# A change to a kernel

A Trainium2 kernel in raw Bass. Each change is traced through the code before it is run; then its result is given, and at the end why.

## The inputs

From the reference program:

~~~python
D_MODEL = 1024
BATCH = 1
SEQ = 256
DEPTH = 1
BLOCK = 128
EPS = 1e-6
MLA_HEADS = 8
MLA_NOPE = 64
MLA_ROPE = 32
MLA_V = 64
MLA_KV_RANK = 256
ROPE_THETA = 10000.0
DIL_PATTERNS = ((128, 1), (512, 4), (2048, 16))
N_DIL_GROUPS = 3
DIL_HEADS = 8
DIL_HEAD_DIM = 64
N_EXPERT_GROUPS = 4
EXPERTS_PER_GROUP = 8
N_EXPERTS = N_EXPERT_GROUPS * EXPERTS_PER_GROUP
TOP_K_EXPERT = 2
D_FF_EXPERT = 256
MLA_Q_COLS = MLA_HEADS * (MLA_NOPE + MLA_ROPE)
DIL_COLS = 3 * N_DIL_GROUPS * DIL_HEADS * DIL_HEAD_DIM
GATE_COLS = 2 * D_MODEL
IN_COLS = MLA_Q_COLS + MLA_KV_RANK + MLA_ROPE + DIL_COLS + GATE_COLS
DEPTH_2 = 2
HEAD_DIM = 128
MOBA_HEADS = 4
RET_HEADS = 4
MOBA_BLOCK = 256
MOBA_TOPK = 3
MOBA_QCHUNK = 32
RET_CHUNK = 128
CONV_WIDTH = 3
PEER_HEADS = 8
PEER_NKEYS = 128
PEER_NEXPERTS = PEER_NKEYS * PEER_NKEYS
PEER_TOPK = 16
PEER_DKEY = 256
PEER_TOKCHUNK = 128
N_EVEN = (DEPTH_2 + 1) // 2
N_ODD = DEPTH_2 // 2
MOBA_W = MOBA_HEADS * HEAD_DIM
RET_W = RET_HEADS * HEAD_DIM
def setup_inputs(seed=0):
    out = dict(first_inputs(seed))
    for name, value in second_inputs(seed + 1).items():
        if name != "x":
            out[name + "_2"] = value
    return out
def setup_inputs(seed=0):
    import zlib
    import numpy as np
    out = dict(_drawn_inputs(seed))
    spreads = {}
    factors = {'b_gate': 8.0,
     'q_norm_mla': 5.386,
     'k_norm_mla': 4.509,
     'q_norm_dil': 8.0,
     'b_router_group': 24.736,
     'b_router_expert': 3.621,
     'norm_ffn_2': 5.43,
     'final_norm_2': 8.004}
    for name, (base, spread) in spreads.items():
        noise = np.random.default_rng([zlib.crc32(name.encode()), seed]).standard_normal(out[name].shape)
        drawn = base * np.exp(spread * noise) if base else spread * noise
        out[name] = jnp.asarray(drawn.astype(out[name].dtype))
    for name, factor in factors.items():
        out[name] = (out[name] * factor).astype(out[name].dtype)
    return out
~~~

## The kernel

This version passes the check below. Parts that the changes do not touch are left out, as marked.

~~~python
from contextlib import ExitStack
import numpy as np
import concourse.bass as bass
from concourse import mybir
P = 128
F32 = mybir.dt.float32
I32 = mybir.dt.int32
U32 = mybir.dt.uint32
ALU = mybir.AluOpType
ACT = mybir.ActivationFunctionType
X = mybir.AxisListType.X
EPS = 1e-6
NEG = -1e30
T = 256
D = 1024
# ... lines 16 to 20 left out
H = 64
NX = 11
NTILE = 16
NOVER = 4
NT = NTILE + NOVER
NONE = 4095.0
# ... lines 27 to 29 left out
        self.sem, self.n, self.now, self.plan = sem, 0, {}, None
    def up(self, *names, by=1):
        self.n += by
        for name in names:
            self.now[name] = self.n
        return by
    def mark(self, name):
        self.now[name] = self.n
    def at(self, name):
        return self.now.get(name, 1) if self.plan is None else self.plan[name]
# ... lines 40 to 63 left out
def build(nc, a, out):
    ctx = ExitStack()
    with ctx:
# ... lines 67 to 72 left out
        def table(missing):
            tables.append(Table(missing))
            return tables[-1]
        pe, ve, ac, po = signal("s_pe_done"), signal("s_dve_done"), signal("s_act_done"), signal("s_pool_done")
        landed = [signal(f"s_slot_landed{i}") for i in range(NSLOT + NX)]
        got = {}
        def fetched(name):
            if name not in got:
                got[name] = signal("s_got_" + name)
            return got[name]
        slot_of, spent = table(0), table((pe.sem, 1))
        emptied = table((ve.sem, 1))
        x = sb("x", [P, 2, D])
        xn = sb("xn", [P, 2, D])
        hT = sb("hT", [P, 8, T])
# ... lines 88 to 95 left out
        banks = ctx.enter_context(nc.psum_tensor("banks", [P, 8, 512], F32))
# ... lines 97 to 139 left out
        bank_of = table(0)
# ... lines 141 to 147 left out
        ssn = {n: sm(2) for n in norms}
# ... lines 149 to 180 left out
        rb = sm(36)
        rw = sm(8, 36)
        iota32, ids, iota128, ones, tri, tri32 = sm(36), sm(4), sm(P), sm(P), sm(P), sm(32)
        i32 = iota32[:, 0:32]
# ... lines 185 to 202 left out
        def chain(e, s):
            if s.n:
                e.wait_ge(s.sem, s.n)
# ... lines 206 to 285 left out
        def gain_fetch(e, n):
            g = fetched("gain_" + n)
            e.dma_start(gain[:, gain_of[n], :], row(gain_src[n], D)).then_inc(g.sem, g.up("all", by=16))
        def act_square(e, n, c):
            e.activation(xn[:, c, :], x[:, c, :], ACT.Square,
                         accum_out=ssn[n][:, c:c + 1]).then_inc(ac.sem, ac.up(("sq", n, c)))
        def dve_mean(e, s, m, name):
            e.tensor_scalar(s, s, 1.0 / m, EPS, ALU.mult, ALU.add).then_inc(ve.sem, ve.up(name))
# ... lines 294 to 298 left out
        def dve_norm(e, n, c):
            e.wait_ge(ac.sem, ac.at(("sq", n, c)))
            dve_mean(e, ssn[n][:, c:c + 1], D, ("ms", n, c))
            dve_normed(e, n, c)
        def dve_normed(e, n, c):
            g = fetched("gain_" + n)
            e.wait_ge(g.sem, g.at("all"))
            e.wait_ge(po.sem, po.at(("ms", n, c)))
            e.scalar_tensor_tensor(xn[:, c, :], x[:, c, :], ssn[n][:, c:c + 1], gain[:, gain_of[n], :],
                                   ALU.mult, ALU.mult).then_inc(ve.sem, ve.up(("xn", n, c)))
# ... lines 309 to 315 left out
        def await_hT(e, n, c):
            e.wait_ge(ac.sem, ac.at(("hT", n, c, 0)))
            e.wait_ge(ve.sem, ve.at(("hT", n, c, 4)))
# ... lines 319 to 356 left out
        def dve_residual(e, n, mid0, mid1):
            def add(c, c0):
                name = ("res" + n, c0, "c", c)
                v = x[:, c, c0:c0 + 512]
                e.wait_ge(pe.sem, pe.at(name))
                e.tensor_tensor(v, v, banks[:, bank_of[name], :], ALU.add).then_inc(ve.sem, ve.up(name))
                emptied[name] = (ve.sem, ve.n)
            add(0, 0)
            add(0, 512)
# ... lines 366 to 375 stand in the diff
            free(e)
            act_square(e, n, 0)
            act_turned_chunk(e, n, 0)
# ... lines 379 to 388 left out
        def nothing(*args):
# ... lines 390 to 436 left out
        def dve_attend(e, tag, jobs, fills, fill, norm):
            E, _ = attend_at[tag]
            for n in range(len(jobs) + 2):
                if n < len(jobs):
# ... lines 441 to 452 left out
                    e.tensor_reduce(mx[:, i, 0:1], E[:, i, 0:wide], X, ALU.max).then_inc(ve.sem, ve.up())
# ... lines 454 to 478 left out
        def dve_normalise(e, tag, c, n, dst, h, dh):
# ... lines 480 to 482 left out
            e.reciprocal(rden[:, 0:h], den[:, 8 * c:8 * c + h]).then_inc(ve.sem, ve.up())
            e.wait_ge(pe.sem, pe.at((tag, "v", n)))
            e.wait_ge(ve.sem, ve.n)
            e.tensor_tensor(dst.rearrange("p (h n) -> p h n", h=h),
                            banks[:, bank_of[name], 0:h * dh].rearrange("p (h n) -> p h n", h=h),
                            rden[:, 0:h].unsqueeze(2).to_broadcast([P, h, dh]), ALU.mult).then_inc(ve.sem, ve.up(name))
# ... lines 489 to 545 left out
        def dve_pairs(e, tag, jobs, among):
            E = E_of[tag]
            n_ = len(jobs) // 2
            def softmax(n):
# ... lines 550 to 563 left out
                e.tensor_reduce(mx[:, i, 0:1], E[i][:, 0:at_], X, ALU.max).then_inc(ve.sem, ve.up())
# ... lines 565 to 567 left out
            def inverse(c):
# ... lines 569 to 572 left out
                e.reciprocal(rden, den[:, 8 * c:8 * c + 8]).then_inc(ve.sem, ve.up())
                e.wait_ge(ve.sem, ve.n)
                e.tensor_copy(rden64_of[tag].rearrange("p (h n) -> p h n", h=8),
                              rden.unsqueeze(2).to_broadcast([P, 8, H])).then_inc(ve.sem, ve.up((tag, "rden", c)))
# ... lines 577 to 702 left out
        def tensor_first(e):
            e.wait_ge(fetched("ident").sem, fetched("ident").at("all"))
# ... lines 705 to 709 left out
            await_hT(e, "attn", 0)
# ... lines 711 to 713 left out
            await_hT(e, "attn", 1)
# ... lines 715 to 774 left out
        def dve_headnorm(e, tag, v, ss, g, n):
            h = v.shape[1]
            sq = scratch[:, 0:h * n].rearrange("p (h n) -> p h n", h=h)
            e.wait_ge(ac.sem, ac.at(("hsq", tag)))
            e.tensor_reduce(ss, sq, X, ALU.add).then_inc(ve.sem, ve.up())
# ... lines 780 to 782 left out
            e.tensor_tensor(v, v, ss.unsqueeze(2).to_broadcast([P, h, n]), ALU.mult).then_inc(ve.sem, ve.up())
            e.wait_ge(ve.sem, ve.n)
            e.tensor_tensor(v, v, g, ALU.mult).then_inc(ve.sem, ve.up())
        def dve_rope(e, v, c_, s_, half, tmp, name):
# ... lines 787 to 797 left out
            e.tensor_tensor(a1, u[0], u[1], ALU.subtract).then_inc(ve.sem, ve.up())
            e.tensor_tensor(a2, u[2], u[3], ALU.add).then_inc(ve.sem, ve.up(name))
        def angles(e):
            MAGIC = 12582912.0
            C1, C2, C3 = 6.28125, 0.0019350051879882812, 3.0199157663448e-7
            e.wait_ge(fetched("pos").sem, fetched("pos").at("all"))
            e.tensor_copy(posf, pos_i[:, :]).then_inc(ve.sem, ve.up())
            e.wait_ge(fetched("freq").sem, fetched("freq").at("all"))
# ... lines 806 to 810 left out
            e.tensor_scalar(kk_, ang, float(1 / (2 * np.pi)), None, ALU.mult).then_inc(ve.sem, ve.up())
# ... lines 812 to 814 left out
            e.tensor_scalar(kk_, kk_, MAGIC, None, ALU.subtract).then_inc(ve.sem, ve.up())
# ... lines 816 to 825 left out
        def vector_first(e):
# ... lines 827 to 836 left out
            e.wait_ge(fetched("nckv").sem, fetched("nckv").at("all"))
# ... lines 838 to 842 left out
            e.wait_ge(fetched("qn_mla").sem, fetched("qn_mla").at("all"))
# ... lines 844 to 848 left out
            e.wait_ge(fetched("kn_mla").sem, fetched("kn_mla").at("all"))
            e.wait_ge(ac.sem, ac.at(("ukv", 512, 1)))
            e.wait_ge(ac.sem, ac.at(("in", 1024, 0)))
            for c in range(2):
                e.tensor_copy(K[:, c, :, 0:64], kv4[:, c, :, 0:64]).then_inc(ve.sem, ve.up())
                e.tensor_copy(K[:, c, :, 64:96],
                              Pj[:, c, 1024:1056].unsqueeze(1).to_broadcast([P, 8, 32])).then_inc(ve.sem, ve.up(("K", c)))
# ... lines 856 to 860 left out
            e.wait_ge(fetched("causal").sem, fetched("causal").at("all"))
            def sums(g):
                for i in range(4 * g, 4 * g + 4):
                    sq = scratch[:, 512 * (i % 2):512 * (i % 2) + 512].rearrange("p (h n) -> p h n", h=8)
                    e.wait_ge(ac.sem, ac.at(("dsq", i)))
                    e.tensor_reduce(ssd[:, 8 * i:8 * i + 8], sq, X, ALU.add).then_inc(ve.sem, ve.up(("dred", i)))
                e.wait_ge(ve.sem, ve.n)
                dve_mean(e, ssd[:, 32 * g:32 * g + 32], 64, ("dms", g))
            def scale_heads(items):
                e.wait_ge(fetched("qn_dil").sem, fetched("qn_dil").at("all"))
                e.wait_ge(fetched("kn_dil").sem, fetched("kn_dil").at("all"))
# ... lines 872 to 891 left out
            e.wait_ge(fetched("band").sem, fetched("band").at("all"))
# ... lines 893 to 916 left out
        def scalar_first(e):
            gain_fetch(e, "attn")
            for c in range(2):
                e.wait_ge(fetched(f"x{c}").sem, fetched(f"x{c}").at("all"))
# ... lines 921 to 926 left out
                            row(a[src].rearrange("l g d -> (l g d)"), 192)).then_inc(g.sem, g.up("all", by=16))
# ... lines 928 to 934 left out
            e.wait_ge(pe.sem, pe.at(("hT", "attn", 1, 4)))
# ... lines 936 to 969 left out
            def among_mla(e, i):
                fill(e, MLA_FILL[i])
                if i in (0, 4, 8):
                    for i_ in range(i, i + 4):
                        g, c, w, _ = DIL[i_]
                        lo = dil_cols(g, w)
                        sq = scratch[:, 512 * (i_ % 2):512 * (i_ % 2) + 512].rearrange("p (h n) -> p h n", h=8)
# ... lines 977 to 999 left out
        def gpsimd_first(e):
# ... lines 1001 to 1004 left out
            e.wait_ge(fetched("x1").sem, fetched("x1").at("all"))
            def bring(name, dst, src):
                g = fetched(name)
                e.dma_start(dst, src).then_inc(g.sem, g.up("all", by=16))
# ... lines 1009 to 1021 left out
            e.memset(ones, 1.0).then_inc(po.sem, po.up("ones"))
# ... lines 1023 to 1028 left out
            e.iota(ids.rearrange("p (c k) -> p c k", c=2), [[2 * P, 2], [1, 2]], base=0, channel_multiplier=2,
                   allow_small_or_imprecise_dtypes=True).then_inc(po.sem, po.up())
            e.wait_ge(po.sem, po.n)
            e.tensor_scalar(ids, ids, -NONE, None, ALU.add).then_inc(po.sem, po.up("ids"))
# ... lines 1033 to 1038 left out
        at = [0]
        def place(n):
            v = arena[:, at[0]:at[0] + n]
            at[0] += n
            assert at[0] <= AR
            return v
        lg = place(72).rearrange("p (c n) -> p c n", c=2)
        oh = place(128).rearrange("p (c k n) -> p c k n", c=2, k=2)
        Ms = place(64).rearrange("p (c n) -> p c n", c=2)
        g8s, s8s, v8s, w8s, w1s = [[place(8) for _ in range(2)] for _ in range(5)]
# ... lines 1049 to 1059 stand in the diff
        tab_r = place(NT).bitcast(U32)
        tab_g = place(NT).bitcast(U32)
        both = place(5 * D)
        xg = both[:, 0:3 * D].rearrange("p (i d) -> p i d", i=3)
        gT = both[:, 3 * D:5 * D].rearrange("p (i k t) -> p i k t", i=2, k=8)
        yb = both[:, 0:4 * D].rearrange("p (c k d) -> p c k d", c=2, k=2)
        he = place(512).rearrange("p (i n) -> p i n", i=2)
        heT = place(512).rearrange("p (i f t) -> p i f t", i=2, f=2)
        ys = place(2 * D).rearrange("p (i d) -> p i d", i=2)
        more = place((NX - 2) * 2048).rearrange("p (i n) -> p i n", i=NX - 2)
        homes = [ring[:, i, :] for i in range(NSLOT)] + [more[:, i, :] for i in range(NX - 2)]
        homes += [xflat, hT[:, :, :].rearrange("p k t -> p (k t)")]
        h_rows = nc.dram_tensor("h_rows", [T, D], F32).ap()
        y_rows = nc.dram_tensor("y_rows", [2 * T, D], F32).ap()
        xg_in = [signal(f"s_xg_landed{i}") for i in range(3)]
        ys_out = [signal(f"s_ys_stored{i}") for i in range(2)]
        xg_in2 = [signal(f"s_xg2_landed{i}") for i in range(3)]
        ys_out2 = [signal(f"s_ys2_stored{i}") for i in range(2)]
# ... lines 1078 to 1081 left out
        def sp_expert(e, n, h, part, second):
# ... lines 1083 to 1086 left out
            elif s == NSLOT + NX - 2:
                e.wait_ge(fetched("h_rows").sem, fetched("h_rows").at("all"))
                e.wait_ge(pe.sem, pe.at(("lg", 1)))
            if n < NTILE:
                src = w_x[n + NTILE * h, part]
# ... lines 1092 to 1096 left out
        def sp_tiles(e, lo, hi):
            second = {}
            def fetch(n, parts_):
                if n >= NTILE and n not in second:
                    o = n - NTILE
                    second[n] = [e.value_load(eo_u[0:1, o + NOVER * h:o + NOVER * h + 1], min_val=0, max_val=31)
                                 for h in range(2)]
                for part in parts_:
                    for h in range(2):
                        sp_expert(e, n, h, part, second.get(n))
            fetch(lo, (0, 1))
            for n in range(lo, hi):
# ... lines 1109 to 1115 stand in the diff
                e.wait_ge(s.sem, s.at(("xg", n)))
                for k in (0, 4):
                    turn(e, ("gT", n, k), [xg[:, i, (k + r) * P:(k + r + 1) * P] for r in range(4)])
            def weights(n, part, m):
# ... lines 1120 to 1125 left out
            def up(n):
                b, before = rings.take(("up", n), hold=True)
                e.wait_ge(ac.sem, ac.at(("gT", n, 0)))
                e.wait_ge(ve.sem, ve.at(("gT", n, 4)))
                if before is not None:
                    e.wait_ge(*emptied[before])
                for part in range(2):
                    wt = weights(n, part, 4)
                    for k in range(4):
                        for h in range(2):
                            r = e.matmul(banks[H * h:H * h + H, b, :], gT[:, n % 2, 4 * part + k, H * h:H * h + H],
                                         wt[h][:, k, :], start=(part == 0 and k == 0), stop=(part == 1 and k == 3))
                    r.then_inc(pe.sem, pe.up(("up", n)))
                    for h in range(2):
                        used(("x", n, h, part))
# ... lines 1141 to 1143 left out
            def down(n):
                e.wait_ge(ac.sem, ac.at(("heT", n)))
                wt = weights(n, 2, 2)
                for hf in range(2):
# ... lines 1148 to 1150 left out
                    for f in range(2):
                        for h in range(2):
                            r = e.matmul(banks[H * h:H * h + H, b, :], heT[:, n % 2, f, H * h:H * h + H],
# ... lines 1154 to 1161 left out
            for n in range(lo, hi):
                if n + 2 < hi:
                    turn_rows(n + 2)
                turn_he(n)
                if n + 1 < hi:
# ... lines 1167 to 1172 stand in the diff
                    e.wait_ge(pe.sem, pe.at(("up", n - 2)))
                act_unload(e, ("gT", n, 0), gT[:, n % 2, 0:4, :], turned(("gT", n, 0), P, 4))
            def up(n):
                e.wait_ge(pe.sem, pe.at(("up", n)))
                if n - 2 >= lo:
                    e.wait_ge(pe.sem, pe.at(("heT", n - 2)))
                e.activation(he[:, n % 2, :], banks[:, bank_of[("up", n)], 0:256],
                             ACT.Silu).then_inc(ac.sem, ac.up(("silu", n)))
# ... lines 1181 to 1183 left out
            for n in range(lo, hi):
                if n + 2 < hi:
# ... lines 1186 to 1188 left out
                act_unload(e, ("heT", n), heT[:, n % 2, :, :], turned(("heT", n), P, 2))
                if n + 1 < hi:
                    up(n + 1)
                if n - 2 >= lo:
# ... lines 1193 to 1199 stand in the diff
                dve_unload(e, ("gT", n, 4), gT[:, n % 2, 4:8, :], turned(("gT", n, 4), P, 4))
            def up(n):
                name = ("up", n)
                hv = he[:, n % 2, :]
                e.wait_ge(ac.sem, ac.at(("silu", n)))
                e.tensor_tensor(hv, hv, banks[:, bank_of[name], 256:512], ALU.mult).then_inc(ve.sem, ve.up(("he", n)))
                emptied[name] = (ve.sem, ve.n)
            rows(lo)
            rows(lo + 1)
            up(lo)
            for n in range(lo, hi):
                if n + 2 < hi:
                    rows(n + 2)
                if n + 1 < hi:
                    up(n + 1)
                if n - 2 >= lo:
# ... lines 1216 to 1221 stand in the diff
                if n - 3 >= lo:
                    e.wait_ge(pe.sem, pe.at(("gT", n - 3, 4)))
                e.indirect_dma_start(xg[:, i, :], None, h_rows,
                                     bass.IndirectOffsetOnAxis(ap=tab_g[:, n:n + 1], axis=0), bounds_check=T - 1,
                                     oob_is_err=False).then_inc(came[i].sem, came[i].up(("xg", n), by=16))
            for n in range(lo, min(lo + 3, hi)):
                rows_in(n)
            for n in (lo, lo + 1):
                if n + 3 < hi:
                    rows_in(n + 3)
            for n in range(lo, hi):
                if n + 5 < hi:
# ... lines 1234 to 1237 left out
                e.indirect_dma_start(y_rows, bass.IndirectOffsetOnAxis(ap=tab_r[:, n:n + 1], axis=0), ys[:, i, :], None,
                                     bounds_check=2 * T - 1, oob_is_err=False).then_inc(
                                         stored[i].sem, stored[i].up(("ys", n), by=16))
        def over_branch(e, some, of, body):
            before = [s.n for s in of]
            with e.If(some > 0):
                body()
            after = [s.n for s in of]
            with e.Else():
                for s, n0, n1 in zip(of, before, after):
                    if n1 > n0:
                        if n0:
                            e.wait_ge(s.sem, n0)
                        e.sem_inc(s.sem, n1 - n0)
        def count_over(e):
            e.wait_ge(ve.sem, ve.at("eo"))
            return e.value_load(eo_u[0:1, 8:9], min_val=0, max_val=2 * NOVER)
        def sync_moe(e):
            sp_residual(e, "ffn", a["c_w_out"])
            past(e, "first", pe, ve, ac)
            rings.widen(NSLOT + NX)
            sp_tiles(e, 0, NTILE)
            over_branch(e, count_over(e), landed, lambda: sp_tiles(e, NTILE, NT))
            rings.narrow(NSLOT)
        def tensor_moe(e):
            def ready(e, c):
                await_hT(e, "m", c)
            def second(e):
                e.wait_ge(ve.sem, ve.at(("m", 512, 1)))
                pe_turn_chunk(e, "m", 1, Pj[:, 1, 5664:6688])
                pe.mark("first")
            def router(e, c):
# ... lines 1270 to 1279 stand in the diff
            pe_residual(e, "ffn", hT, second, nothing, lambda e: router(e, 0), ready)
            router(e, 1)
            rings.drop(("lg", 0))
            rings.drop(("lg", 1))
            def bank(name):
                b, before = rings.take(name)
# ... lines 1286 to 1447 stand in the diff
            for c in range(2):
                e.wait_ge(fetched(f"yb{c}").sem, fetched(f"yb{c}").at("all"))
                for k in range(2):
                    chain(e, ve)
                    e.scalar_tensor_tensor(x[:, c, :], yb[:, c, k, :], wk[:, 2 * c + k:2 * c + k + 1], x[:, c, :],
                                           ALU.mult, ALU.add).then_inc(ve.sem, ve.up(("x", "mix0", c)))
                dve_norm(e, "mix0", c)
        def scalar_moe(e):
            g = fetched("h_rows")
            def store_rows(e, c):
                e.wait_ge(ve.sem, ve.at(("xn", "ffn", c)))
                e.dma_start(h_rows[c * P:(c + 1) * P, :], xn[:, c, :]).then_inc(g.sem, g.up("all", by=16))
            act_residual(e, "ffn", lambda e: store_rows(e, 0), nothing, lambda e: past(e, "first", pe))
            store_rows(e, 1)
            for c in range(2):
                g8, u8, w1, w8 = g8s[c], u8s[c], w1s[c], w8s[c]
                e.wait_ge(ve.sem, ve.at(("wneg", c)))
                e.activation(w8[:, 0:4], g8[:, 0:4], ACT.Exp, bias=w1[:, 0:1],
                             accum_out=w1[:, 1:2]).then_inc(ac.sem, ac.up())
                e.wait_ge(ac.sem, ac.n)
                e.activation(w8[:, 0:2], u8[:, 0:2], ACT.Exp, bias=w1[:, 3:4],
                             accum_out=w1[:, 6:7]).then_inc(ac.sem, ac.up(("wexp", c)))
# ... lines 1470 to 1472 left out
            for c in range(2):
                for i in range(2):
                    e.wait_ge(ys_out[i].sem, ys_out[i].at("all"))
                g = fetched(f"yb{c}")
                e.dma_start(yb[:, c], y_view[:, c]).then_inc(g.sem, g.up("all", by=16))
# ... lines 1478 to 1487 left out
        def gpsimd_moe(e):
# ... lines 1489 to 1491 left out
            e.wait_ge(fetched("h_rows").sem, fetched("h_rows").at("all"))
            e.wait_ge(ve.sem, ve.at("tab"))
# ... lines 1494 to 1509 left out
        tab = arena[:, 12800:13056].rearrange("p (s c n) -> p s c n", s=2, c=2)
# ... lines 1511 to 1529 left out
        def sync_even(e):
            for j in (0, 1):
                for k in (0, 4):
                    if (j, k) == (0, 4):
                        for c in range(2):
                            e.wait_ge(fetched(f"yb{c}").sem, fetched(f"yb{c}").at("all"))
# ... lines 1536 to 1590 left out
        def tensor_even(e):
# ... lines 1592 to 1595 left out
            e.wait_ge(ac.sem, ac.at(("hT", "mix0", 0, 4)))
# ... lines 1597 to 1599 left out
            await_hT(e, "mix0", 1)
# ... lines 1601 to 1610 left out
            def among(e, n):
                if n == 6:
                    turn_kinds((2, 3))
                if n == 7:
                    pe_turn_cat(e, 0, 0)
                    e.wait_ge(fetched("dec").sem, fetched("dec").at("all"))
# ... lines 1617 to 1640 left out
            await_hT(e, "ffn20", 0)
# ... lines 1642 to 1672 left out
        def vector_even(e):
# ... lines 1674 to 1688 left out
            e.wait_ge(fetched("tab").sem, fetched("tab").at("all"))
# ... lines 1690 to 1693 left out
            def among(e, n):
# ... lines 1695 to 1700 left out
                if n == 7:
                    e.wait_ge(fetched("dec").sem, fetched("dec").at("all"))
# ... lines 1703 to 1721 left out
            e.wait_ge(ac.sem, ac.at(("sq", "ffn20", 0)))
# ... lines 1723 to 1751 left out
                e.dma_start(dst, a[src]).then_inc(g.sem, g.up("all", by=16))
# ... lines 1753 to 1798 left out
        at[0] = 0
# ... lines 1800 to 1891 left out
        def pe_score(e, L, h, cs_):
            lo, hi = P * cs_[0], P * (cs_[-1] + 1)
# ... lines 1894 to 1910 left out
            e.wait_ge(g.sem, g.at("all"))
# ... lines 1912 to 1918 left out
        def act_score(e, L, h, cs_):
            lo, hi = P * cs_[0], P * (cs_[-1] + 1)
# ... lines 1921 to 1937 left out
        def pe_beside(e, what):
            kind = what[0]
            if kind == "second":
                await_hT(e, "ffn20", 1)
# ... lines 1942 to 1948 left out
            if kind == "in":
                _, c, j, k = what
                name, w = ("O", c, j), ("odd", c, j, k - k % 4)
                if k == 0:
# ... lines 1953 to 1955 left out
                    await_hT(e, "mix1", c)
# ... lines 1957 to 2064 left out
                e.wait_ge(ac.sem, ac.at(("sq", n, c)))
# ... lines 2066 to 2088 left out
                e.wait_ge(g.sem, g.at("all"))
# ... lines 2090 to 2115 left out
            def step(r, *names):
                r.then_inc(ve.sem, ve.up(*names))
# ... lines 2118 to 2198 left out
        def pe_value(e, m):
            L, c, h, k = SLOTS[m]
            first, last = (h, k) == (0, 0), m == last_on_pe(m)
# ... lines 2202 to 2315 left out
                e.dma_start(out[0, c * P:(c + 1) * P, :], xn[:, c, :]).then_inc(g.sem, g.up("all", by=16))
            for c in range(2):
                g = fetched(f"out{c}")
                e.wait_ge(g.sem, g.at("all"))
# ... lines 2320 to 2362 left out
def constants():
# ... lines 2364 to 2369 left out
    for dil in (1, 4, 16):
        ok = (d >= 0) & (d % dil == 0) & (d <= 128 * dil)
# ... lines 2372 to 2379 left out
    tab = np.stack([np.cos(ang), np.sin(ang)]).astype(np.float32)
# ... lines 2381 to 2383 left out
    for h in range(4):
        lg = np.log(1.0 - 2.0 ** (-5.0 - h))
# ... lines 2386 to 2398 left out
def kernel(**inputs):
# ... lines 2400 to 2406 left out
    gate, up, down = [np.asarray(data.pop(n))[0] for n in ("w_gate", "w_up", "w_down")]
# ... lines 2408 to 2427 left out
    for name, v in data.items():
        arrays[f"in_{name}_dram"] = v
        args[name] = nc.dram_tensor(f"in_{name}_dram", v.shape, mybir.dt.from_np(v.dtype),
# ... lines 2431 to 2436 left out
~~~

## The check

Each version is built for the chip and then run in the instruction-level simulator with its race detector on. The run must end, and the outputs must be finite and agree with the reference within bounds. A version can fail by a data race, a semaphore race, a deadlock, NaN or inf, wrong values, a read of memory that it has not written, or a refusal by the build. The simulator fills memory that was never written with NaN and refuses most reads of bytes that still belong to an earlier tile.

## Change 1, to the kernel above

~~~diff
--- before.py
+++ after.py
@@ -366,10 +366,12 @@
             dve_norm(e, n, 0)
             add(1, 0)
             dve_turned_chunk(e, n, 0)
+            add(1, 512)
+            e.wait_ge(ac.sem, ac.at(("sq", n, 1)))
+            dve_mean(e, ssn[n][:, 1:2], D, ("ms", n, 1))
             mid0(e)
+            dve_normed(e, n, 1)
             mid1(e)
-            add(1, 512)
-            dve_norm(e, n, 1)
             dve_turned_chunk(e, n, 1)
         def act_residual(e, n, mid0, mid1, free):
             e.wait_ge(ve.sem, ve.at(("res" + n, 512, "c", 0)))
@@ -1049,11 +1051,10 @@
         u8s = [place(8) for _ in range(2)]
         idx = place(16).bitcast(U32)
         gone = place(4)
-        rowhot, tilehot = place(4 * P), place(4 * NT)
-        ek, wk, rk, ok, fk, hk = place(4), place(4), place(4), place(4), place(4), place(4)
-        rks = place(96)
+        rowhot, tilehot = place(4 * P), place(4 * NTILE)
+        ek, wk, rk, ok, fk, hk, pk = [place(4) for _ in range(7)]
         extra, oi, oo, eqo = place(32), place(32), place(32), place(32)
-        jk = place(32)
+        jk = place(128).rearrange("p (m n) -> p m n", m=4)
         extraT = place(128)
         eo = place(12)
         eo_u = place(12).bitcast(U32)
@@ -1109,7 +1110,7 @@
                 if n + 1 < hi:
                     fetch(n + 1, (0, 1))
                 fetch(n, (2,))
-        def pe_tiles(e, lo, hi, came):
+        def pe_tiles(e, lo, hi, came, also):
             def turn_rows(n):
                 i = n % 3
                 s = came[i]
@@ -1167,6 +1168,7 @@
                     up(n + 1)
                     rings.drop(("up", n + 1))
                 down(n)
+                also(n)
         def act_tiles(e, lo, hi, stored):
             def rows(n):
                 if n - 2 >= lo:
@@ -1193,7 +1195,7 @@
                     s = stored[n % 2]
                     e.wait_ge(s.sem, s.at(("ys", n - 2)))
                 act_unload(e, ("down", n, 0), ys[:, n % 2, 0:512], banks[:, bank_of[("down", n, 0)], :])
-        def dve_tiles(e, lo, hi, stored):
+        def dve_tiles(e, lo, hi, stored, also):
             def rows(n):
                 if n - 2 >= lo:
                     e.wait_ge(pe.sem, pe.at(("up", n - 2)))
@@ -1216,6 +1218,7 @@
                     s = stored[n % 2]
                     e.wait_ge(s.sem, s.at(("ys", n - 2)))
                 dve_unload(e, ("down", n, 1), ys[:, n % 2, 512:1024], banks[:, bank_of[("down", n, 1)], :])
+                also(n)
         def pool_tiles(e, lo, hi, came, stored):
             def rows_in(n):
                 i = n % 3
@@ -1270,10 +1273,12 @@
                 b, before = rings.take(("lg", c), hold=True)
                 if before is not None:
                     e.wait_ge(*emptied[before])
-                await_hT(e, "ffn", c)
                 for name in ("rbg", "rbe", "rwg", "rwe"):
                     e.wait_ge(fetched(name).sem, fetched(name).at("all"))
+                e.wait_ge(ac.sem, ac.at(("hT", "ffn", c, 0)))
                 for k in range(8):
+                    if k == 4:
+                        e.wait_ge(ve.sem, ve.at(("hT", "ffn", c, 4)))
                     r = e.matmul(banks[:, b, 0:36], hT[:, k, c * P:(c + 1) * P], rw[:, k, :],
                                  start=(k == 0), stop=(k == 7))
                 r.then_inc(pe.sem, pe.up(("lg", c)))
@@ -1286,162 +1291,221 @@
                 if before is not None:
                     e.wait_ge(*emptied[before])
                 return b
-            b = bank("ranks")
+            b = bank(("rank", 0))
             e.wait_ge(fetched("tri").sem, fetched("tri").at("all"))
             e.wait_ge(po.sem, po.at("ones"))
+            e.wait_ge(ve.sem, ve.at(("Ms", 0)))
+            e.matmul(banks[:, b, 0:32], tri, Ms[:, 0, :], start=True, stop=True).then_inc(pe.sem, pe.up(("rank", 0)))
+            b = bank(("rank", 1))
+            e.matmul(banks[:, b, 0:32], ones, Ms[:, 0, :], start=True, stop=False)
             e.wait_ge(ve.sem, ve.at(("Ms", 1)))
-            e.matmul(banks[:, b, 0:32], tri, Ms[:, 0, :], start=True, stop=True)
-            e.matmul(banks[:, b, 32:64], tri, Ms[:, 1, :], start=True, stop=False)
-            e.matmul(banks[:, b, 32:64], ones, Ms[:, 0, :], start=False, stop=True)
-            e.matmul(banks[:, b, 64:96], ones, Ms[:, 0, :], start=True, stop=False)
-            e.matmul(banks[:, b, 64:96], ones, Ms[:, 1, :], start=False, stop=True).then_inc(pe.sem, pe.up("ranks"))
-            b = bank("counts")
-            e.matmul(banks[0:32, b, 0:P], Ms[:, 0, :], ones, start=True, stop=False)
-            e.matmul(banks[0:32, b, 0:P], Ms[:, 1, :], ones, start=False, stop=True).then_inc(pe.sem, pe.up("counts"))
-            b = bank("order")
-            e.wait_ge(fetched("tri32").sem, fetched("tri32").at("all"))
-            e.wait_ge(ve.sem, ve.at("extraT"))
-            e.matmul(banks[:, b, 0:32], extraT[0:32, :], tri32[0:32, :], start=True,
-                     stop=True).then_inc(pe.sem, pe.up("order"))
+            e.matmul(banks[:, b, 0:32], tri, Ms[:, 1, :], start=False, stop=True).then_inc(pe.sem, pe.up(("rank", 1)))
             b = bank("table")
-            e.wait_ge(ve.sem, ve.at("hots"))
             for m in range(4):
-                r = e.matmul(banks[:, b, 0:NT], rowhot[:, P * m:P * (m + 1)], tilehot[:, NT * m:NT * (m + 1)],
+                if m % 2 == 0:
+                    e.wait_ge(ve.sem, ve.at(("hots", m // 2)))
+                r = e.matmul(banks[:, b, 0:NTILE], rowhot[:, P * m:P * (m + 1)], tilehot[:, NTILE * m:NTILE * (m + 1)],
                              start=(m == 0), stop=(m == 3))
             r.then_inc(pe.sem, pe.up("table"))
-            pe_tiles(e, 0, NTILE, xg_in)
-            over_branch(e, count_over(e), [pe], lambda: pe_tiles(e, NTILE, NT, xg_in2))
+            def beside_tiles(n):
+                if n == 0:
+                    b = bank("counts")
+                    e.matmul(banks[0:32, b, 0:P], Ms[:, 0, :], ones, start=True, stop=False)
+                    e.matmul(banks[0:32, b, 0:P], Ms[:, 1, :], ones, start=False,
+                             stop=True).then_inc(pe.sem, pe.up("counts"))
+                    b = bank("totals")
+                    e.matmul(banks[:, b, 0:32], ones, Ms[:, 0, :], start=True, stop=False)
+                    e.matmul(banks[:, b, 0:32], ones, Ms[:, 1, :], start=False,
+                             stop=True).then_inc(pe.sem, pe.up("totals"))
+                if n == 1:
+                    b = bank("order")
+                    e.wait_ge(fetched("tri32").sem, fetched("tri32").at("all"))
+                    e.wait_ge(ve.sem, ve.at("extraT"))
+                    e.matmul(banks[:, b, 0:32], extraT[0:32, :], tri32[0:32, :], start=True,
+                             stop=True).then_inc(pe.sem, pe.up("order"))
+                if n == 2:
+                    b = bank("table2")
+                    e.wait_ge(ve.sem, ve.at("hots2"))
+                    for m in range(4):
+                        r = e.matmul(banks[:, b, 0:NOVER], rowhot[:, P * m:P * (m + 1)],
+                                     tilehot[:, NOVER * m:NOVER * (m + 1)], start=(m == 0), stop=(m == 3))
+                    r.then_inc(pe.sem, pe.up("table2"))
+            pe_tiles(e, 0, NTILE, xg_in, beside_tiles)
+            over_branch(e, count_over(e), [pe], lambda: pe_tiles(e, NTILE, NT, xg_in2, nothing))
         def vector_moe(e):
             past(e, "first", pe, ac)
             for c in range(2):
                 e.memset(g8s[c], NEG).then_inc(ve.sem, ve.up())
-            dve_residual(e, "ffn", nothing, nothing)
             def step(r, *names):
                 r.then_inc(ve.sem, ve.up(*names))
             def choose(c):
-                l, g8, s8, v8, u8, w1 = lg[:, c, :], g8s[c], s8s[c], v8s[c], u8s[c], w1s[c]
+                l, g8, s8, v8, u8, w1 = lg[:, c, 4:36], g8s[c], s8s[c], v8s[c], u8s[c], w1s[c]
+                b = bank_of[("lg", c)]
+                ec = ek[:, 2 * c:2 * c + 2]
                 e.wait_ge(pe.sem, pe.at(("lg", c)))
                 chain(e, ve)
-                step(e.tensor_tensor(l, banks[:, bank_of[("lg", c)], 0:36], rb, ALU.add))
+                step(e.tensor_tensor(g8[:, 0:4], banks[:, b, 0:4], rb[:, 0:4], ALU.add))
+                step(e.tensor_tensor(l, banks[:, b, 4:36], rb[:, 4:36], ALU.add))
                 emptied[("lg", c)] = (ve.sem, ve.n)
-                chain(e, ve)
-                step(e.tensor_copy(g8[:, 0:4], l[:, 0:4]))
+                yield
                 chain(e, ve)
                 step(e.max(v8, g8))
+                yield
                 chain(e, ve)
                 step(e.max_index(idx[:, 0:8], v8, g8))
+                yield
                 chain(e, ve)
                 step(e.tensor_copy(w1[:, 2:3], idx[:, 0:1]))
+                yield
                 chain(e, ve)
                 step(e.tensor_scalar(gone, i32[:, 0:4], w1[:, 2:3], None, ALU.is_equal))
+                yield
                 sel = Ms[:, c, :].rearrange("p (g e) -> p g e", g=4)
                 chain(e, ve)
-                step(e.tensor_tensor(sel, l[:, 4:36].rearrange("p (g e) -> p g e", g=4),
+                step(e.tensor_tensor(sel, l.rearrange("p (g e) -> p g e", g=4),
                                      gone.unsqueeze(2).to_broadcast([P, 4, 8]), ALU.mult))
+                yield
                 chain(e, ve)
                 step(e.tensor_reduce(s8, sel.rearrange("p g e -> p e g"), X, ALU.add))
+                yield
                 chain(e, ve)
                 step(e.max(u8, s8))
+                yield
                 chain(e, ve)
                 step(e.max_index(idx[:, 8:16], u8, s8))
+                yield
                 chain(e, ve)
                 step(e.tensor_copy(w1[:, 4:6], idx[:, 8:10]))
-                chain(e, ve)
-                step(e.scalar_tensor_tensor(ek[:, 2 * c:2 * c + 2], w1[:, 2:3].to_broadcast([P, 2]), 8.0, w1[:, 4:6],
-                                            ALU.mult, ALU.add))
+                yield
+                chain(e, ve)
+                step(e.scalar_tensor_tensor(ec, w1[:, 2:3].to_broadcast([P, 2]), 8.0, w1[:, 4:6], ALU.mult, ALU.add))
+                yield
                 chain(e, ve)
                 for k in range(2):
-                    step(e.tensor_scalar(oh[:, c, k, :], i32, ek[:, 2 * c + k:2 * c + k + 1], None, ALU.is_equal))
+                    step(e.tensor_scalar(oh[:, c, k, :], i32, ec[:, k:k + 1], None, ALU.is_equal))
+                yield
                 chain(e, ve)
                 step(e.tensor_tensor(Ms[:, c, :], oh[:, c, 0, :], oh[:, c, 1, :], ALU.add), ("Ms", c))
+            def whose_tile(c):
+                ec, hc, tc = (v[:, 2 * c:2 * c + 2] for v in (ek, hk, ok))
+                step(e.tensor_scalar(hc, ec, float(NTILE), float(H), ALU.is_ge, ALU.mult))
+                chain(e, ve)
+                step(e.scalar_tensor_tensor(tc, hc, -float(NTILE) / H, ec, ALU.mult, ALU.add))
+                chain(e, ve)
+                for m in (2 * c, 2 * c + 1):
+                    step(e.tensor_scalar(tilehot[:, NTILE * m:NTILE * (m + 1)], i32[:, 0:NTILE], ok[:, m:m + 1],
+                                         ids[:, m:m + 1], ALU.is_equal, ALU.mult))
+            def whose_place(c):
+                rc, hc, vc, pc = (v[:, 2 * c:2 * c + 2] for v in (rk, hk, fk, pk))
+                e.wait_ge(pe.sem, pe.at(("rank", c)))
+                chain(e, ve)
+                for k in range(2):
+                    step(e.tensor_tensor_reduce(jk[:, k, :], oh[:, c, k, :], banks[:, bank_of[("rank", c)], 0:32], 1.0,
+                                                0.0, ALU.mult, ALU.add, rc[:, k:k + 1]))
+                emptied[("rank", c)] = (ve.sem, ve.n)
+                chain(e, ve)
+                step(e.tensor_tensor(pc, rc, hc, ALU.add))
+                step(e.tensor_scalar(vc, rc, float(H), None, ALU.is_lt))
+                chain(e, ve)
+                for m in (2 * c, 2 * c + 1):
+                    step(e.tensor_scalar(rowhot[:, P * m:P * (m + 1)], iota128, pk[:, m:m + 1], fk[:, m:m + 1],
+                                         ALU.is_equal, ALU.mult), ("hots", c))
+            first = choose(0)
+            def some(n):
+                for _ in range(n):
+                    next(first, None)
+            dve_residual(e, "ffn", lambda e: some(3), lambda e: some(5))
+            for _ in first:
+                pass
             e.wait_ge(po.sem, po.at("ids"))
-            choose(0)
-            choose(1)
+            whose_tile(0)
+            for _ in choose(1):
+                pass
+            whose_place(0)
+            whose_tile(1)
+            whose_place(1)
+            for c in range(2):
+                v8, u8, w1 = v8s[c], u8s[c], w1s[c]
+                step(e.tensor_scalar(w1[:, 0:1], v8[:, 0:1], -1.0, None, ALU.mult))
+                step(e.tensor_scalar(w1[:, 3:4], u8[:, 0:1], -1.0, None, ALU.mult), ("wneg", c))
+            def to_rows(lo, hi, b, name):
+                step(e.tensor_scalar(tab_r[:, lo:hi], banks[:, b, 0:hi - lo], NONE, None, ALU.add))
+                chain(e, ve)
+                step(e.tensor_scalar(tab_g[:, lo:hi], tab_r[:, lo:hi], 1, None, ALU.logical_shift_right), name)
+            e.wait_ge(pe.sem, pe.at("table"))
+            to_rows(0, NTILE, bank_of["table"], "tab")
+            emptied["table"] = (ve.sem, ve.n)
             def halves_beyond(dst, count, *names):
                 step(e.tensor_scalar(dst, count, float(H), None, ALU.is_gt))
                 for n in (2 * H, 3 * H):
                     chain(e, ve)
                     step(e.scalar_tensor_tensor(dst, count, float(n), dst, ALU.is_gt, ALU.add), *names)
-            e.wait_ge(pe.sem, pe.at("counts"))
-            halves_beyond(extraT[0:32, :], banks[0:32, bank_of["counts"], 0:P], "extraT")
-            emptied["counts"] = (ve.sem, ve.n)
-            step(e.tensor_copy(rks, banks[:, bank_of["ranks"], 0:96]))
-            emptied["ranks"] = (ve.sem, ve.n)
-            for c in range(2):
-                for k in range(2):
+            def beside_tiles(n):
+                if n == 0:
+                    e.wait_ge(pe.sem, pe.at("counts"))
                     chain(e, ve)
-                    step(e.tensor_tensor_reduce(jk, oh[:, c, k, :], rks[:, 32 * c:32 * c + 32], 1.0, 0.0, ALU.mult,
-                                                ALU.add, rk[:, 2 * c + k:2 * c + k + 1]))
-            chain(e, ve)
-            step(e.tensor_scalar(fk, rk, float(H), None, ALU.is_ge))
-            for n in (2 * H, 3 * H):
-                chain(e, ve)
-                step(e.scalar_tensor_tensor(fk, rk, float(n), fk, ALU.is_ge, ALU.add))
-            chain(e, ve)
-            step(e.scalar_tensor_tensor(rk, fk, -float(H), rk, ALU.mult, ALU.add))
-            e.wait_ge(pe.sem, pe.at("order"))
-            step(e.tensor_copy(oo, banks[:, bank_of["order"], 0:32]))
-            emptied["order"] = (ve.sem, ve.n)
-            for c in range(2):
-                for k in range(2):
+                    halves_beyond(extraT[0:32, :], banks[0:32, bank_of["counts"], 0:P], "extraT")
+                    emptied["counts"] = (ve.sem, ve.n)
+                    step(e.tensor_scalar(fk, rk, float(H), None, ALU.is_ge))
+                    for m in (2 * H, 3 * H):
+                        chain(e, ve)
+                        step(e.scalar_tensor_tensor(fk, rk, float(m), fk, ALU.is_ge, ALU.add))
                     chain(e, ve)
-                    step(e.tensor_tensor_reduce(jk, oh[:, c, k, :], oo, 1.0, 0.0, ALU.mult, ALU.add,
-                                                ok[:, 2 * c + k:2 * c + k + 1]))
-            chain(e, ve)
-            step(e.tensor_tensor(ok, ok, fk, ALU.add))
-            chain(e, ve)
-            step(e.tensor_tensor(ok, ok, ek, ALU.subtract))
-            step(e.tensor_scalar(fk, fk, 1.0, None, ALU.is_ge))
-            chain(e, ve)
-            step(e.scalar_tensor_tensor(ok, ok, 31.0, fk, ALU.add, ALU.mult))
-            chain(e, ve)
-            step(e.tensor_tensor(ok, ok, ek, ALU.add))
-            chain(e, ve)
-            step(e.tensor_scalar(hk, ok, 16.0, None, ALU.is_ge))
-            step(e.tensor_scalar(fk, ok, 36.0, None, ALU.is_ge))
-            step(e.tensor_scalar(ek, ok, 32.0, None, ALU.is_ge))
-            chain(e, ve)
-            step(e.scalar_tensor_tensor(ok, hk, -16.0, ok, ALU.mult, ALU.add))
-            step(e.tensor_tensor(hk, hk, ek, ALU.subtract))
-            chain(e, ve)
-            step(e.scalar_tensor_tensor(ok, fk, -4.0, ok, ALU.mult, ALU.add))
-            step(e.tensor_tensor(hk, hk, fk, ALU.add))
-            chain(e, ve)
-            step(e.scalar_tensor_tensor(rk, hk, float(H), rk, ALU.mult, ALU.add))
-            chain(e, ve)
-            for m in range(4):
-                step(e.tensor_scalar(rowhot[:, P * m:P * (m + 1)], iota128, rk[:, m:m + 1], None, ALU.is_equal))
-                step(e.tensor_scalar(tilehot[:, NT * m:NT * (m + 1)], iota32[:, 0:NT], ok[:, m:m + 1], ids[:, m:m + 1],
-                                     ALU.is_equal, ALU.mult), "hots")
-            e.wait_ge(pe.sem, pe.at("table"))
-            step(e.tensor_scalar(tab_r, banks[:, bank_of["table"], 0:NT], NONE, None, ALU.add))
-            emptied["table"] = (ve.sem, ve.n)
-            chain(e, ve)
-            step(e.tensor_scalar(tab_g, tab_r, 1, None, ALU.logical_shift_right), "tab")
-            halves_beyond(extra, rks[:, 64:96])
-            chain(e, ve)
-            step(e.tensor_reduce(eo[:, 8:9], extra, X, ALU.add))
-            step(e.tensor_tensor(extra, extra, oo, ALU.add))
-            for o in range(2 * NOVER):
-                chain(e, ve)
-                step(e.tensor_scalar(eqo, extra, float(o), None, ALU.is_gt))
-                step(e.scalar_tensor_tensor(oi, oo, float(o), i32, ALU.is_le, ALU.mult))
-                chain(e, ve)
-                step(e.tensor_tensor_reduce(jk, eqo, oi, 1.0, 0.0, ALU.mult, ALU.add, eo[:, o:o + 1]))
-            chain(e, ve)
-            step(e.tensor_copy(eo_u[:, 0:9], eo[:, 0:9]), "eo")
-            for c in range(2):
-                v8, u8, w1, w8 = v8s[c], u8s[c], w1s[c], w8s[c]
-                step(e.tensor_scalar(w1[:, 0:1], v8[:, 0:1], -1.0, None, ALU.mult))
-                step(e.tensor_scalar(w1[:, 3:4], u8[:, 0:1], -1.0, None, ALU.mult), ("wneg", c))
-                e.wait_ge(ac.sem, ac.at(("wexp", c)))
-                step(e.tensor_scalar(w1[:, 6:7], w1[:, 6:7], w1[:, 1:2], None, ALU.mult))
-                chain(e, ve)
-                step(e.reciprocal(w1[:, 6:7], w1[:, 6:7]))
-                chain(e, ve)
-                step(e.tensor_scalar(wk[:, 2 * c:2 * c + 2], w8[:, 0:2], w1[:, 6:7], None, ALU.mult))
-            dve_tiles(e, 0, NTILE, ys_out)
-            over_branch(e, count_over(e), [ve], lambda: dve_tiles(e, NTILE, NT, ys_out2))
+                    step(e.scalar_tensor_tensor(rk, fk, -float(H), rk, ALU.mult, ALU.add))
+                if n == 1:
+                    e.wait_ge(pe.sem, pe.at("order"))
+                    chain(e, ve)
+                    step(e.tensor_copy(oo, banks[:, bank_of["order"], 0:32]))
+                    emptied["order"] = (ve.sem, ve.n)
+                    chain(e, ve)
+                    for m in range(4):
+                        step(e.tensor_tensor_reduce(jk[:, m, :], oh[:, m // 2, m % 2, :], oo, 1.0, 0.0, ALU.mult, ALU.add,
+                                                    ok[:, m:m + 1]))
+                    chain(e, ve)
+                    step(e.tensor_tensor(ok, ok, fk, ALU.add))
+                    step(e.tensor_scalar(fk, fk, 1.0, None, ALU.is_ge))
+                    chain(e, ve)
+                    step(e.tensor_scalar(hk, ok, float(NOVER + 1), None, ALU.is_ge))
+                    chain(e, ve)
+                    step(e.scalar_tensor_tensor(ok, hk, -float(NOVER), ok, ALU.mult, ALU.add))
+                    step(e.scalar_tensor_tensor(pk, hk, float(H), rk, ALU.mult, ALU.add))
+                    chain(e, ve)
+                    for m in range(4):
+                        step(e.tensor_scalar(rowhot[:, P * m:P * (m + 1)], iota128, pk[:, m:m + 1], fk[:, m:m + 1],
+                                             ALU.is_equal, ALU.mult))
+                        step(e.tensor_scalar(tilehot[:, NOVER * m:NOVER * (m + 1)], i32[:, 1:1 + NOVER], ok[:, m:m + 1],
+                                             ids[:, m:m + 1], ALU.is_equal, ALU.mult), "hots2")
+                if n == 2:
+                    e.wait_ge(pe.sem, pe.at("table2"))
+                    chain(e, ve)
+                    to_rows(NTILE, NT, bank_of["table2"], "tab2")
+                    emptied["table2"] = (ve.sem, ve.n)
+                    e.wait_ge(pe.sem, pe.at("totals"))
+                    halves_beyond(extra, banks[:, bank_of["totals"], 0:32])
+                    emptied["totals"] = (ve.sem, ve.n)
+                    chain(e, ve)
+                    step(e.tensor_reduce(eo[:, 8:9], extra, X, ALU.add))
+                    step(e.tensor_tensor(extra, extra, oo, ALU.add))
+                if 3 <= n < 3 + NOVER:
+                    for o in (2 * (n - 3), 2 * (n - 3) + 1):
+                        chain(e, ve)
+                        step(e.tensor_scalar(eqo, extra, float(o), None, ALU.is_gt))
+                        step(e.scalar_tensor_tensor(oi, oo, float(o), i32, ALU.is_le, ALU.mult))
+                        chain(e, ve)
+                        step(e.tensor_tensor_reduce(jk[:, 0, :], eqo, oi, 1.0, 0.0, ALU.mult, ALU.add, eo[:, o:o + 1]))
+                if n == 3 + NOVER:
+                    chain(e, ve)
+                    step(e.tensor_copy(eo_u[:, 0:9], eo[:, 0:9]), "eo")
+                    for c in range(2):
+                        w1, w8 = w1s[c], w8s[c]
+                        e.wait_ge(ac.sem, ac.at(("wexp", c)))
+                        step(e.tensor_scalar(w1[:, 6:7], w1[:, 6:7], w1[:, 1:2], None, ALU.mult))
+                        chain(e, ve)
+                        step(e.reciprocal(w1[:, 6:7], w1[:, 6:7]))
+                        chain(e, ve)
+                        step(e.tensor_scalar(wk[:, 2 * c:2 * c + 2], w8[:, 0:2], w1[:, 6:7], None, ALU.mult))
+            dve_tiles(e, 0, NTILE, ys_out, beside_tiles)
+            over_branch(e, count_over(e), [ve], lambda: dve_tiles(e, NTILE, NT, ys_out2, nothing))
             e.wait_ge(po.sem, po.at("over"))
             for i in range(2):
                 e.wait_ge(ys_out[i].sem, ys_out[i].at("all"))
~~~

### Trace

1. Hunks in order.
- `dve_residual`: `add(1, 512)`, the wait on `("sq", n, 1)` and `dve_mean` move before `mid0`. `dve_normed` goes between the mids. Touches x, xn, ssn, gain, banks, pe, ve, ac, po.
- Arena: `tilehot` 80 to 64, `pk` added, `rks` dropped, `jk` 32 to 128.
- `pe_tiles` and `dve_tiles`: new `also(n)` after each tile's down work.
- `router`: the ve wait for hT moves to k == 4.
- `tensor_moe`: banks `("rank", 0)`, `("rank", 1)` and `table` before the tiles; `counts` and `totals` after tile 0, `order` after tile 1, `table2` after tile 2.
- `vector_moe`: `choose` becomes a generator, run partly in the mids; `whose_tile` and `whose_place` are new; overflow work moves into `beside_tiles` at n = 0 to 7.

2. Arena size. The changes sum to -16 + 4 - 96 + 96 = -12 floats. The assert `at[0] <= AR` is no nearer. The fixed view `arena[:, 12800:13056]` fell at offset 3164 of `more` and now falls at 3176, still inside its slot 1 (2048 to 4096). No space fault here.

3. Does the early `choose(0)` read `i32` before Pool wrote it? `some(3)` covers the logits, `max` and `max_index`. `some(5)` covers the copy, `gone` (which reads `i32`), `sel`, the reduce and `max`. The wait on `po.at("ids")` now comes later. However `dve_norm(e, n, 0)` already ran `e.wait_ge(po.sem, po.at(("ms", n, c)))` for "ffn", on a cumulative Pool count that stands above the increments of `gpsimd_first`, where the constants are written. That wait closes it. `rb` is covered by the PE waits on `rbg` and `rbe` ahead of `("lg", 0)`.

4. Can the residual deadlock? DVE `mid0` waits for `("lg", 0)` before it writes `xn` chunk 1. If the PE ran `router(e, 0)` only after turning chunk 1, there would be a cycle. The body of `pe_residual` is left out. `router(e, 0)` is passed to it as a middle callback and `router(e, 1)` follows the call, which fits router 0 standing before the chunk 1 turn. No fault is claimed.

5. Router: k = 0..3 need the ACT half of hT, k = 4..7 the DVE half. The ve wait stands at k == 4, so each half is guarded.

6. Main table arithmetic. For expert 20: `hc` = 64, `tc` = 20 - 16 = 4, place = rank + 64, and `fk` requires rank < 64. For expert 3: `hc` = 0, tile 3. Empty cells give 0 + 4095, out of bounds for both indirect DMAs (255 and 511; 4095 >> 1 = 2047). Rank for chunk 1 is ones·Ms0 + tri·Ms1 in one group with one start. These values hold.

7. Dependent DVE steps. `whose_tile(0)` begins with a read of `ec`; the chain before the `oh` writes already waited for `ec`. `hc` to `tc` to `tilehot` has a chain between each. In `whose_place`, `rc` is followed by a chain, then `pc` and `vc`, then a chain before `rowhot`. `jk` has separate slices for the unchained reductions. These are ordered.

8. Reuse of `rowhot` and `tilehot` at n = 1: does the PE still read the first versions? DVE passed `e.wait_ge(pe.sem, pe.at("table"))` before the tiles, and "table" is signalled by the last matmul that reads them. Closed.

9. Overflow arithmetic. An extra row has `fk` 1 to 3, `ok` becomes 1 to 7, from 5 on minus 4 with `hk` = 1, and `i32[:, 1:5]` matches 1 to 4. Other rows are masked by `fk` = 0. Right.

10. When is each new PSUM bank emptied, against when the PE reuses it? `bank(name)` calls `rings.take(name)` with no hold and then `e.wait_ge(*emptied[before])`. `counts` is emptied in the DVE's `also(0)` and `order` in `also(1)`. `totals` is taken by the PE after `down(0)`, but DVE sets `emptied["totals"]` only in `also(2)`, after `e.wait_ge(pe.sem, pe.at("table2"))`. The PE issues `table2` only after `down(2)`.

11. Count the PE's bank takes after `totals`. Tile iteration n = 1: `turn_rows(3)` turns `("gT", 3, 0)` and `("gT", 3, 4)`, takes 1 and 2; `turn_he(1)`, take 3; `up(2)`, take 4; `down(1)` both halves, takes 5 and 6; then `order`, take 7. Iteration n = 2 starts with `turn_rows(4)`: `("gT", 4, 0)` is take 8. `banks` is `[P, 8, 512]`, eight banks. The body of the ring is left out, but its interface hands back `before`, the previous tenant, and has a hold to keep a bank out of rotation. `totals` has no hold, so a rotation over eight banks gives its bank to take 8; a smaller ring or a held bank gives it sooner.

12. Could a different rotation avoid it? From `totals` to `table2` there are takes 1 to 7, then gT4 twice, heT2, up3 and two down halves: 13 takes. `up` is dropped right after its use (`rings.drop(("up", n + 1))`), so no bank is left outside rotation. Any cyclic order over at most eight banks returns to `totals` within 13 takes.

13. Follow the wait. At the reuse the PE waits for the ve value of `emptied["totals"]`. DVE reaches that instruction only after unloading `("down", 2, 1)` and after `table2`. Both need the PE to pass `turn_rows(4)` and the rest of iteration 2. The PE queue keeps matmuls in program order, as the Trainium skill's TensorE page states, and a wait ahead in that stream holds what follows. PE waits for DVE, DVE waits for PE: a closed cycle, independent of timing.

14. Remaining places. `table2` is emptied in the same `also(2)` soon after its matmul, with no cycle. `eo` is ready at n = 7, before `count_over` on PE and DVE. SP's `count_over` follows its 16 tiles of fetches, and the DVE's n = 7 does not need it. `wneg` precedes the tiles, so ACT's Exp does not wait on tile work.

15. Weighing. Values, arena and DVE chains hold. The `totals` bank, kept full from `also(0)` on the PE to `also(2)` on DVE across more takes than there are banks, is met on every schedule. The only reservation is the unseen ring body. The forecast is a hang around tile 2, with the PE waiting for the bank of `totals`.

Verdict before the run: it deadlocks (chance of passing: 12 in 100).

### Result

The version deadlocked.

~~~text
DeadlockException: Deadlock detected!
simulate(): machine quiescent with 24 timeline(s) still parked — deadlock:
  core 0 I-11578: parked on SemWait { wait: SyncWait { sync_type: semaphore, id: 100, ant_name: Some("s_pe_done"), wait_mode: sem_ge_imm, wait_value: Some(245), wait_reg: None }, receive_overhead_ns: 8 }
  core 0 I-13927: parked on SemWait { wait: SyncWait { sync_type: semaphore, id: 100, ant_name: Some("s_pe_done"), wait_mode: sem_ge_imm, wait_value: Some(246), wait_reg: None }, receive_overhead_ns: 8 }
  core 0 I-1986: parked on SemWait { wait: SyncWait { sync_type: semaphore, id: 101, ant_name: Some("s_dve_done"), wait_mode: sem_ge_imm, wait_value: Some(379), wait_reg: None }, receive_overhead_ns: 29 }
[cut]
~~~

## Trying a fix

Steps 10 to 13 found this. The wait on s_dve_done for 379 is likely the PE's, at the reused bank of "totals"; the waits on s_pe_done for 245 and 246 likely belong to engines it starves. The cut message names no engine. The bank must be emptied in also(0).

~~~diff
--- before.py
+++ after.py
@@ -1447,4 +1447,7 @@
                     halves_beyond(extraT[0:32, :], banks[0:32, bank_of["counts"], 0:P], "extraT")
                     emptied["counts"] = (ve.sem, ve.n)
+                    e.wait_ge(pe.sem, pe.at("totals"))
+                    halves_beyond(extra, banks[:, bank_of["totals"], 0:32])
+                    emptied["totals"] = (ve.sem, ve.n)
                     step(e.tensor_scalar(fk, rk, float(H), None, ALU.is_ge))
                     for m in (2 * H, 3 * H):
@@ -1481,7 +1484,4 @@
                     to_rows(NTILE, NT, bank_of["table2"], "tab2")
                     emptied["table2"] = (ve.sem, ve.n)
-                    e.wait_ge(pe.sem, pe.at("totals"))
-                    halves_beyond(extra, banks[:, bank_of["totals"], 0:32])
-                    emptied["totals"] = (ve.sem, ve.n)
                     chain(e, ve)
                     step(e.tensor_reduce(eo[:, 8:9], extra, X, ALU.add))
~~~

The PE signals "totals" right after "counts", before tile 1, so the DVE can empty both banks in also(0) without later PE work. `extra` has its own place and stays untouched until the reduce at n == 2, where a chain still stands. No space or step count changes. The risk is a second cycle in a left-out body, such as the residual or the ring, since the message names no engine. Chance of passing: 80 in 100.

The patched version passed the check.

The pass bears out that late emptying of the `totals` bank caused the hang; the patched version was not run on a chip. The patch cures the fault and keeps the interleaving, but three more DVE steps now precede the rest of `also(0)`. The cause's "must be emptied in also(0)" is too strong: issuing the `totals` matmuls beside `table2` would also break the cycle. Which engines were parked rests on left-out lines.

## Why change 1 failed

The rule comes from the printed code: `bank(name)` takes a PSUM bank and runs `e.wait_ge(*emptied[before])`, so emptying a bank must not need PE work that stands behind its next take. In the kernel before the change, `e.tensor_copy(rks, banks[:, bank_of["ranks"], 0:96])` freed the totals' bank before the tiles.

A chip would hang too (not run): the waits are in the engines' streams, and the Trainium skill's page on debugging hangs lists unsatisfiable semaphore waits as a cause.

The trace in hindsight. Steps 10 to 13 decided it, and they hold: seven takes through `order`, the eighth at `("gT", 4, 0)` and thirteen before `table2`. The arena change of -12 floats and the offsets 3164 and 3176 in steps 2 hold as well.

Steps 11 and 12 rested on the unseen body of the ring, and step 4 guessed the callback order inside `pe_residual`. The parks and the pass after moving only the `totals` read settle that this bank caused the hang, and that the rest of the patched version, the new residual order included, runs in the simulator. The exact take at which PE stops stays likely.

To carry over. When work is interleaved into a loop that rotates PSUM banks, count the takes between each bank's fill and the instruction that empties it. Check that the emptying does not wait for work the filling engine issues after that bank comes round again.
